# A change to a kernel

A Trainium2 kernel in raw Bass. Each change is traced through the code before it is run; then its result is given, and at the end why.

## The inputs

From the reference program:

~~~python
D_MODEL = 1024
BATCH = 1
SEQ = 256
DEPTH = 4
GRID_W = 64
CTX_LEN = 256
N_MIXERS = 3
N_CONV_LAYERS = (DEPTH + 2) // 3
N_SSM_LAYERS = (DEPTH + 1) // 3
N_ATTN_LAYERS = DEPTH // 3
DEEPNORM_ALPHA = (2 * DEPTH) ** 0.25
DEEPNORM_BETA = (8 * DEPTH) ** -0.25
LN_EPS = 1e-5
RMS_EPS = 1e-6
CONV_WIDTH = 31
SSM_D_INNER = 2 * D_MODEL
SSM_HEAD_DIM = 64
SSM_HEADS = SSM_D_INNER // SSM_HEAD_DIM
SSM_GROUPS = 8
SSM_HPG = SSM_HEADS // SSM_GROUPS
SSM_STATE = 128
SSM_CONV_WIDTH = 5
SSM_CHUNK = 128
SSM_BC = SSM_GROUPS * SSM_STATE
SSM_XBC = SSM_D_INNER + 2 * SSM_BC
SSM_IN = SSM_D_INNER + SSM_XBC + 2 * SSM_HEADS
ATTN_HEAD_DIM = 64
ATTN_HEADS = D_MODEL // ATTN_HEAD_DIM
ATTN_KV_HEADS = 4
ATTN_Q_PER_KV = ATTN_HEADS // ATTN_KV_HEADS
ATTN_QKV = (ATTN_HEADS + 2 * ATTN_KV_HEADS) * ATTN_HEAD_DIM
ATTN_BLOCK = 128
ROPE_THETA = 10000.0
FFN_HIDDEN = -(-8 * D_MODEL // (3 * 256)) * 256
F32 = jnp.float32
kernel_name = "hybrid_conv_ssd_gqa_diffusion_trunk"
~~~

The reference program's inputs, by name, type and shape:

~~~text
x: float32 [1, 256, 1024]
c: float32 [1, 1024]
ctx: float32 [1, 256, 1024]
c_ctx: float32 [1024]
ada_w: float32 [4, 1024, 6144]
ada_b: float32 [4, 6144]
ln_mix_g: float32 [4, 1024]
ln_mix_b: float32 [4, 1024]
ln_ffn_g: float32 [4, 1024]
ln_ffn_b: float32 [4, 1024]
ffn_w1: float32 [4, 1024, 2816]
ffn_w3: float32 [4, 1024, 2816]
ffn_w2: float32 [4, 2816, 1024]
conv_pw1_w: float32 [2, 1024, 2048]
conv_pw1_b: float32 [2, 2048]
conv_dw_w: float32 [2, 31, 1024]
conv_dw_b: float32 [2, 1024]
conv_norm_g: float32 [2, 1024]
conv_norm_b: float32 [2, 1024]
conv_pw2_w: float32 [2, 1024, 1024]
conv_pw2_b: float32 [2, 1024]
ssm_in_w: float32 [1, 1024, 6208]
ssm_conv_w: float32 [1, 5, 4096]
ssm_conv_b: float32 [1, 4096]
ssm_a_log: float32 [1, 64]
ssm_dt_bias: float32 [1, 64]
ssm_d: float32 [1, 32]
ssm_norm_g: float32 [1, 2048]
ssm_out_w: float32 [1, 2048, 1024]
attn_qkv_w: float32 [1, 1024, 1536]
attn_q_norm: float32 [1, 64]
attn_k_norm: float32 [1, 64]
attn_out_w: float32 [1, 1024, 1024]
~~~

## The kernel

This version passes the check below. Parts that the changes do not touch are left out, as marked.

~~~python
from contextlib import ExitStack
import numpy as np
import concourse.bass as bass
from concourse import mybir
F32 = mybir.dt.float32
F32R = mybir.dt.float32r
ALU = mybir.AluOpType
ACT = mybir.ActivationFunctionType
P = 128
D = 1024
KT = D // P
SEG = 256
N = 2 * SEG
DEPTH = 4
MIX, FFN = 0, 1
ALPHA = (2 * DEPTH) ** 0.25
# ... lines 17 to 21 left out
HT = FH // P
FG = HT // 2
DI = 2 * D
GROUPS = 8
HPG = 4
HD = 64
CW = 5
XW = SEG + CW - 1
CH = 128
NC = N // CH
PE_TAPS = {0: 9, 3: 11}
CONV_LAYERS, SSM_LAYER, ATTN_LAYER = (0, 3), 1, 2
UNIT = 8 * P
CHUNKS = 6 * D // N
# ... lines 36 to 44 left out
OPERANDS = [((MIX, 0), 8), (("conv", 0), 8), ((FFN, 0), 8), ((MIX, 1), 8), (("ssm", 1), 16), ((FFN, 1), 8), ((MIX, 2), 8),
            (("attn", 2), 8), ((FFN, 2), 8), ((MIX, 3), 8), (("conv", 3), 8), ((FFN, 3), 8)]
X_BASE = {key: sum(n for _, n in OPERANDS[:i]) for i, (key, _) in enumerate(OPERANDS)}
def params():
    at, out = 0, {}
# ... lines 50 to 59 left out
PAR, NPAR = params()
CST = {"ident": 0, "mask_f": 128, "mask_b": 256, "sel": 384}
NCST = 386
ATT = {"rot": NCST, "headmean": NCST + 128, "cos": NCST + 256, "sin": NCST + 512}
NATT = 768
def program(nc, xT, condT, par_d, cst_d, adaw, wstream, out_d, layers=DEPTH):
    root = ExitStack()
    with root:
        def sb(name, shape, dt=F32, scope=root):
            return scope.enter_context(nc.sbuf_tensor(name, shape, dt))
# ... lines 70 to 78 left out
        cst = sb("cst_sb", [P, NCST])
# ... lines 80 to 86 left out
        act_tmp = sb("act_tmp", [P, 2, N])
# ... lines 88 to 92 left out
        bank = [root.enter_context(nc.psum_tensor(f"bank{i}", [P, N], F32)) for i in range(8)]
# ... lines 94 to 106 left out
        with ExitStack() as s:
            yall = sb("yall", [P, 16 * N], F32, s)
            with ExitStack() as s2:
                xc = sb("xc", [P, 2, 4, N], F32, s2)
                zs = sb("zs", [P, 2, N], F32, s2)
                xraw = sb("xraw", [P, 4, 2, XW], F32, s2)
                xdt = sb("xdt", [P, 2, NC, HPG * HD], F32, s2)
# ... lines 114 to 120 stand in the diff
                tg = sb("tg", [P, 4 * NC, 2, HPG], F32, s2)
                pick = sb("pick", [P, 2 * HPG, P], F32, s2)
                sconv = sb("sconv_g", [P, 4, CW + 1], F32, s2)
            with ExitStack() as s2:
                x2h = sb("x2h", [P, KT, N], F32R, s2)
                x2l = sb("x2l", [P, KT, N], F32R, s2)
                gsq = sb("gsq", [P, 2, 2, N], F32, s2)
                grs = sb("grs", [P, 2, N], F32, s2)
# ... lines 129 to 155 left out
        x_ready = sem("x_ready")
# ... lines 157 to 174 left out
        pair_free = {L: sem(f"pair_free{L}") for L in range(layers)}
        pair_done = {L: sem(f"pair_done{L}") for L in range(layers)}
        gate_done = {L: sem(f"gate_done{L}") for L in range(layers)}
        hid_ready = {L: sem(f"hid_ready{L}") for L in range(layers)}
# ... lines 179 to 184 left out
        dt_read = sem("dt_read")
        dt_neg = sem("dt_neg")
        dt_log = sem("dt_log")
        a_ready = sem("a_ready")
# ... lines 189 to 202 left out
        st_read = sem("st_read")
        pick_ready = sem("pick_ready")
        r_done = sem("r_done")
        seg_ready = sem("seg_ready")
        seg_exp = sem("seg_exp")
        e_ready = sem("e_ready")
        m_ready = sem("m_ready")
        ce_ready = sem("ce_ready")
        yh_done = sem("yh_done")
# ... lines 212 to 227 left out
        q_ready = sem("q_ready")
        sc_done = sem("sc_done")
        mx_ready = sem("mx_ready")
        ex_ready = sem("ex_ready")
        pr_ready = sem("pr_ready")
# ... lines 233 to 238 stand in the diff
        def segs(L):
            return (0, 1) if L < ATTN_LAYER else (1,)
        def first(L):
            return segs(L)[0] * SEG
        def tok(L):
            return slice(first(L), N)
# ... lines 245 to 247 left out
        def split_slot(n):
# ... lines 249 to 251 left out
            at = HT * SEG + (u - 2) * UNIT
            return hidh[:, at:at + UNIT], hidl[:, at:at + UNIT]
        def col(name, k, width=1):
            at = PAR[name][0]
            return par[:, at + k:at + k + width]
        def modc(L, m, k, c):
            at = (m * KT + k) * 2 + c
# ... lines 259 to 267 left out
        def _(sp):
            sp.dma_start(condraw[:, :, :], condT).then_inc(cond_landed, 16)
            for c in range(EARLY):
                sp.dma_start(ada_early[:, c, :, :], adaw[c, :, :, :]).then_inc(early_landed[c], 16)
                if c == 0:
                    sp.dma_start(cst[:, :], cst_d[:, 0:NCST]).then_inc(par_landed, 16)
# ... lines 274 to 310 left out
        def _(act):
            def load_ada(c, slot, used_before):
                if used_before is not None:
                    act.wait_ge(ada_used, used_before)
                act.dma_start(ada[:, slot, :, :], adaw[c, :, slot * 4:slot * 4 + 4, :]).then_inc(ada_landed[slot], 16)
# ... lines 316 to 335 left out
            def first_residual():
                for k in range(KT):
                    act.wait_ge(x_ready, k + 1)
                    for c in range(2):
                        t = slice(c * SEG, (c + 1) * SEG)
                        ins = act.activation(h[:, k, t], h[:, k, t], ACT.Identity, scale=ALPHA, bias=gbias[:, k, c:c + 1])
                    ins.then_inc(ah_ready, 1)
            def squares(kind, L, src, tiles):
                li = NORMS.index((kind, L))
                for m in tiles:
# ... lines 346 to 350 left out
                    act.activation(act_tmp[:, m % 2, tok(L)], src(m), ACT.Square).then_inc(sq_ready, 1)
            def inverse_deviation(kind, L):
                act.wait_ge(var_ready, NORMS.index((kind, L)) + 1)
                act.activation(rs[:, tok(L)], tmp[:, 1, tok(L)], ACT.Ln, bias=col("eps_ln", 0))
                act.drain()
                act.activation(rs[:, tok(L)], rs[:, tok(L)], ACT.Exp, scale=-0.5).then_inc(rstd_ready, 1)
            def post_norm(L, which, a, end):
# ... lines 358 to 363 stand in the diff
                high_parts(early, early + 1)
                squares(which, L, src, range(4, KT))
                inverse_deviation(which, L)
                final = which == FFN and L == layers - 1
                def next_residual(k):
                    act.wait_ge(x_ready, x0 + k + 1)
                    act.activation(h[:, k, tok(L)], h[:, k, tok(L)], ACT.Identity, scale=affine[:, 32 + k:33 + k],
                                   bias=affine[:, 40 + k:41 + k]).then_inc(ah_ready, 1)
                if final:
                    for k in range(KT):
                        act.wait_ge(u_ready, KT * li + k + 1)
                        act.activation(src(k), src(k), ACT.Identity, scale=col(f"ln_ffn_g{L}", k),
                                       bias=col(f"ln_ffn_b{L}", k)).then_inc(h_ready, 1)
                    return
                x0 = X_BASE[(FFN, L) if which == MIX else (MIX, L + 1)]
                for k in range(KT):
                    act.wait_ge(u_ready, KT * li + k + 1)
                    for c in segs(L):
                        t = slice(c * SEG, (c + 1) * SEG)
                        ins = act.activation(act_tmp[:, k % 2, t], h[:, k, t], ACT.Identity,
                                             scale=affine[:, 2 * k + c:2 * k + c + 1],
                                             bias=affine[:, 16 + 2 * k + c:17 + 2 * k + c])
                    ins.then_inc(xf_ready, 1)
# ... lines 387 to 393 left out
            def conv_mixer(L):
                j = CONV_LAYERS.index(L)
                act.preload_act_table_set("sigmoid_and_others")
                def pair(g, skip=0):
                    for c in range(skip, 3):
                        high_part(mix_base(L) + ring(mix_base(L)) + c, g)
                    for p in range(2):
# ... lines 401 to 405 left out
                        act.activation(act_tmp[:, p, tok(L)], bank[2 * p + 1][:, tok(L)], ACT.Sigmoid,
                                       bias=par[:, bass.ds(g * 2 + (PAR[f"pw1_b{j}"][0] + KT + p), 1)]
                                       ).then_inc(cgate_done[L], 1)
                    high_part(mix_base(L) + ring(mix_base(L)) + 3, g)
                    for p in range(2):
                        act.wait_ge(cpair_free[L], g * 2 + p + 3)
                        for i in range(PE_TAPS[L]):
                            w = par[:, bass.ds(g * (2 * (TAPS + 1)) + (p * (TAPS + 1) + PAR[f"dw{j}"][0] + i), 1)]
                            ins = act.activation(diag[:, p, i, :], cst[:, 0:P], ACT.Copy, scale=w)
                        ins.then_inc(diag_ready[L], 1)
# ... lines 416 to 439 left out
                    lead += 2
                post_norm(L, MIX, lead, ffn_base(L))
            def ffn(L):
                act.preload_act_table_set("silu_and_others")
# ... lines 444 to 453 stand in the diff
                    if L + 1 < layers:
                        load_ada(g + (c0 + 1), 0, g * 2 + (2 * c0 + 1))
                        load_ada(g + (c0 + 1), 1, g * 2 + (2 * c0 + 2))
                    high_part(ffn_base(L) + lead + 2, g)
# ... lines 458 to 480 left out
                act.activation(xc[:, par, r, :], tmp[:, r % 2, :], ACT.Silu).then_inc(xc_ready, 1)
            def ssm_group(it, gg):
                g = it * 2 + gg
                last = isinstance(it, int) and gg == 1
# ... lines 485 to 494 stand in the diff
                    r = role if last else (role - 2) % 6
                    ssm_project(it * 12 + (5 + 6 * gg + r), role)
                    high_part(base + r, it, 12)
                def silu(r):
                    if not last:
                        ssm_silu(g + 1, 1 - gg, r)
                unit(2)
                unit(3)
# ... lines 503 to 516 stand in the diff
                decay(7)
# ... lines 518 to 530 stand in the diff
                project(1)
                project(2)
                act.wait_ge(cum_ready, 1)
                for c in range(NC):
                    cols = slice(c * CH, (c + 1) * CH)
                    for rows, end in ((slice(0, 32), (c + 1) * CH - 1), (slice(32, 64), c * CH)):
                        ins = act.activation(t(7)[rows, cols], cum[rows, cols], ACT.Exp, scale=-1.0,
                                             bias=cum[rows, end:end + 1])
                ins.then_inc(w_ready, 1)
# ... lines 540 to 563 left out
                for g in range(GROUPS):
# ... lines 565 to 571 left out
                    act.activation(grs[:, g % 2, :], grs[:, g % 2, :], ACT.Exp, scale=-0.5).then_inc(grs_ready, 1)
# ... lines 573 to 575 left out
            def attn_mixer():
# ... lines 577 to 593 left out
                def head_scales(c0, src):
                    for e in range(2):
                        act.activation(act_tmp[:, e, :], src(e), ACT.Square).then_inc(hsq_ready, 1)
                    for e in range(2):
                        act.wait_ge(hms_done, c0 + e + 1)
                        act.activation(rsh[:, e, :], bank[4 + e][:, :], ACT.Ln, bias=col("eps_rms", 0))
                    act.drain()
                    for e in range(2):
                        act.activation(rsh[:, e, :], rsh[:, e, :], ACT.Exp, scale=-0.5).then_inc(hrs_ready, 1)
                    act.wait_ge(hn_ready, c0 + 2)
# ... lines 604 to 606 left out
                def numerators(t, s):
                    act.wait_ge(mx_ready, t + 1)
                    act.activation(prob[:, s % 4, :], bank[s % 4][:, :], ACT.Exp, scale=0.125,
                                   bias=asm_[:, s % 4, 1:2], accum_out=asm_[:, s % 4, 2:3]).then_inc(ex_ready, 1)
# ... lines 611 to 637 left out
        def _(pe):
# ... lines 639 to 660 left out
            def out_product(n0, L, operand):
                for s in range(2):
                    for ku in range(4):
# ... lines 664 to 666 left out
                        if operand == "attn":
                            pe.wait_ge(x_ready, X_BASE[operand, L] + KT)
# ... lines 669 to 673 left out
            def shift(L, which):
                pe.wait_ge(zsum_ready, 2 * L + which + 1)
                pe.matmul(bank[0][:, tok(L)], meanm[:, 1, :], part[0][:, tok(L)], start=True, stop=True
                          ).then_inc(shift_done, 1)
            def moments(L, which, late):
                i = 2 * L + which
                for j in (2, 3) if late else (0, 1):
                    if j:
# ... lines 682 to 684 left out
                        if j == 3:
                            mm.then_inc(delta_done, 1)
# ... lines 687 to 689 left out
            def conv_shift(L, src):
# ... lines 691 to 693 left out
                mm.then_inc(shift_done, 1)
            def conv_moments(L, src):
                li = NORMS.index(("conv", L))
                for m in range(KT):
                    pe.wait_ge(d_ready, KT * li + m + 1)
                    mm = pe.matmul(bank[1][:, tok(L)], meanm[:, 0, :], src(m), start=m == 0, stop=m == KT - 1)
                    if m == KT - 1:
                        mm.then_inc(delta_done, 1)
# ... lines 702 to 704 left out
            def ada_rows(c, b=4, early=False):
                for s in range(2):
                    if early:
                        pe.wait_ge(early_landed[c], 16)
                    else:
                        pe.wait_ge(ada_landed[s], c * 16 + (16 - 16 * EARLY))
                    for k in range(4):
                        w = ada_early[:, c, 4 * s + k, :] if early else ada[:, s, k, :]
                        mm = pe.matmul(bank[b][32 * k:32 * k + 32, :], cond[:, 4 * s + k, :], w,
                                       start=s == 0, stop=s == 1)
                    mm.then_inc(ada_used, 1)
            def ada_columns(c, b=5, at=0):
# ... lines 717 to 720 left out
                mm.then_inc(ada_col, 1)
            def conv_mixer(L):
# ... lines 723 to 731 left out
                def taps(g):
                    for p in range(2):
                        pe.wait_ge(diag_ready[L], g * 2 + p + 1)
                        for i in range(PE_TAPS[L]):
                            mm = pe.matmul(half(bank[4 + p][:, :])[:, segs(L)[0]:2, :], diag[:, p, i, :],
                                           vbuf[:, p, segs(L)[0]:2, i:i + SEG], start=i == 0, stop=i == PE_TAPS[L] - 1)
                        mm.then_inc(taps_done[L], 1)
# ... lines 739 to 757 left out
                taps(3)
                conv_moments(L, z)
                out_product(mix_base(L) + 16, L, "conv")
            def ffn(L):
# ... lines 762 to 778 stand in the diff
                    at = bass.ds(k * (N - first(L)), N - first(L))
                    return hidh[:, at], hidl[:, at]
                pe.wait_ge(pair_free[L], 2 + HT)
                for s in range(2):
                    if s == 1 and L + 1 < layers:
                        pe.wait_ge(mod_ready, CHUNKS * (L + 2))
# ... lines 785 to 802 left out
            def one_tile(q, slot, to, first=False):
                n = q + mix_base(SSM_LAYER)
                pe.wait_ge(split_ready, n + 1)
                for k in range(KT):
                    w = slice(k * P, (k + 1) * P)
                    if first:
                        pe.wait_ge(x_ready, X_BASE[MIX, SSM_LAYER] + k + 1)
                    for i, (a, b) in enumerate(((wh, xh), (wl, xh), (wh, xl))):
                        mm = pe.matmul(to[:, :], a[:, slot, w], b[:, k, :], start=k == 0 and i == 0,
                                       stop=k == KT - 1 and i == 2)
                mm.then_inc(split_free, 1)
            ORDER = ((0, 1, 2, 3), (1, 0, 3, 2))
            def ssm_group(it, gg):
# ... lines 816 to 818 left out
                ch = lambda c: slice(c * CH, (c + 1) * CH)
                ident = cst[:, 0:P]
                def unit(role):
                    if last and role > 1:
                        return
                    r = role if last else (role - 2) % 6
                    q = it * 12 + (5 + 6 * gg + r)
# ... lines 826 to 852 stand in the diff
                mm.then_inc(bt_done, 1)
                for c in range(NC):
                    for t in range(2):
                        at = (c % 2) * 2 * P + t * P
                        mm = pe.transpose(bank[4 + c // 2][:, at:at + P], x0[:, t, ch(c)], ident)
                mm.then_inc(xt_done, 1)
                for c in range(NC):
                    mm = pe.matmul(bank[3][:, ch(c)], B[:, ch(c)], C[:, ch(c)], start=True, stop=True)
                mm.then_inc(cb_done, 1)
                unit(2)
                pe.wait_ge(cb_read, g + 1)
                for d in range(2):
# ... lines 865 to 867 left out
                    for i in range(3):
                        to, at = STATES[3 * d + i]
                        mm = pe.matmul(bank[to][:, at * 256:at * 256 + 256], btok[:, ORDER[d][i], :],
                                       xw[:, ORDER[d][i], :], start=True, stop=True)
                    mm.then_inc(st_done, 1)
# ... lines 873 to 896 stand in the diff
                    if q == 2:
                        pe.wait_ge(dt_read, 1)
                    if q > 2:
                        pe.wait_ge(proj_read, q - 2)
                    one_tile(q, (mix_base(SSM_LAYER) + q) % 2, bank[(q + 1) % 2], q == 0)
                pe.wait_ge(rows_ready, 1)
                for q, src in enumerate((cum[0:64, :], t(0), t(7))):
                    for c in range(NC):
                        at = (q % 2) * 256 + c * 64
# ... lines 906 to 914 left out
                n0 = mix_base(SSM_LAYER) + 49
# ... lines 916 to 918 left out
                def group_square(g):
# ... lines 920 to 922 left out
                    for e in range(2):
                        mm = pe.matmul(bank[4 + g % 2][:, :], meanm[:, 0, :], gsq[:, g % 2, e, :], start=e == 0, stop=e == 1)
                    mm.then_inc(gsq_used, 1)
                group_square(0)
                for s in range(2):
                    for ku in range(8):
# ... lines 929 to 932 left out
                        pe.wait_ge(x_ready, X_BASE["ssm", SSM_LAYER] + 2 * ku + 2)
# ... lines 934 to 939 left out
            def attn_mixer():
# ... lines 941 to 956 left out
                mm.then_inc(vt_done, 1)
                pe.wait_ge(vt_read, 1)
                pe.wait_ge(att_landed, 16)
                def head_products(c0, rotated, cols):
                    for e in range(2):
                        pe.wait_ge(hsq_ready, c0 + e + 1)
                        pe.matmul(bank[4 + e][:, :], att[:, ATT["headmean"] - NCST:ATT["headmean"] - NCST + P], act_tmp[:, e, :],
                                  start=True, stop=True).then_inc(hms_done, 1)
                    for e in range(2):
                        pe.wait_ge(hn_ready, c0 + e + 1)
# ... lines 967 to 979 left out
                def steps(it, last):
                    for s in range(9):
# ... lines 982 to 986 left out
                        if s < 8:
# ... lines 988 to 991 left out
                            mm.then_inc(ptr_done, 1)
# ... lines 993 to 1022 left out
        def _(dve):
# ... lines 1024 to 1168 left out
            def conv_mixer(L):
# ... lines 1170 to 1177 left out
                def pair(g, last, counted):
# ... lines 1179 to 1208 left out
                    for p in range(2):
# ... lines 1210 to 1213 left out
                        if last:
                            ins.then_inc(d_ready, 1)
                        elif counted:
                            ins.then_inc(z_ready, 1)
# ... lines 1218 to 1222 left out
                if L == 0:
                    dve.wait_ge(ada_col, CHUNKS)
                    dve.tensor_tensor(mod[:, 0, 8 * EARLY:96], bank[7][:, 0:96 - 8 * EARLY],
                                      col("ada_b", 8 * EARLY, 96 - 8 * EARLY), ALU.add).then_inc(mod_ready, CHUNKS - EARLY)
                    finish_mod(0, (4,))
                    dve.memset(credit[:, 2:3], 0.0).then_inc(mod_done, 1)
                for m in range(KT + 1):
# ... lines 1230 to 1237 left out
                    if m:
                        dve.tensor_tensor(xl[:, m - 1, tok(L)], z(m - 1), xh[:, m - 1, tok(L)].bitcast(F32), ALU.subtract
                                          ).then_inc(x_ready, 1)
            def ffn(L):
                with dve.Fori(0, FG) as g:
                    if L + 1 < layers:
                        ada_to_sbuf(g + CHUNKS * (L + 1))
                    for p in range(2):
# ... lines 1246 to 1250 left out
                        dve.tensor_tensor(hidh[:, at], s, y, ALU.mult).then_inc(pair_free[L], 1)
# ... lines 1252 to 1260 left out
            def ssm_conv(g, r):
                if r == 0:
                    at = PAR["sconv"][0]
# ... lines 1264 to 1275 left out
                for tap in range(CW):
                    v, w = xraw[:, r, :, tap:tap + SEG], sconv[:, r, tap:tap + 1]
                    if tap == 0:
                        ins = dve.tensor_scalar(acc, v, w, sconv[:, r, CW:CW + 1], ALU.mult, ALU.add)
                    else:
                        dve.drain()
                        ins = dve.scalar_tensor_tensor(acc, v, w, acc, ALU.mult, ALU.add)
                ins.then_inc(conv_done, 1)
            ORDER = ((0, 1, 2, 3), (1, 0, 3, 2))
            def ssm_group(it, gg):
                g = it * 2 + gg
                last = isinstance(it, int) and gg == 1
                heads4 = lambda a: a.rearrange("p c (r f) -> p c r f", r=HPG)
                def wide(a, n):
# ... lines 1290 to 1299 stand in the diff
                dve.wait_ge(cb_done, g + 1)
                for d, mask in enumerate(("mask_f", "mask_b")):
                    m = cst[:, CST[mask]:CST[mask] + P].unsqueeze(1).broadcast_to([P, NC, P])
                    ins = dve.tensor_tensor(cbm[:, d, :].rearrange("p (c f) -> p c f", c=NC),
                                            bank[3][:, :].rearrange("p (c f) -> p c f", c=NC), m, ALU.mult)
                ins.then_inc(cb_read, 1)
                dve.drain()
                dve.wait_ge(xt_done, g + 1)
                def scaled_x(dst, q, d):
                    for b in range(2):
                        f = tg[:, q * NC + 2 * b:q * NC + 2 * b + 2, d, :]
                        ins = dve.tensor_tensor(heads4(dst[:, 2 * b:2 * b + 2, :]),
# ... lines 1312 to 1314 left out
                def states(d):
                    dve.wait_ge(st_done, g * 2 + d + 1)
                    for i in range(3):
                        to, at = STATES[3 * d + i]
                        new = bank[to][:, at * 256:at * 256 + 256]
                        if i == 0:
                            ins = dve.tensor_copy(hst[:, d, 0, :], new)
# ... lines 1322 to 1329 left out
                        ins = dve.tensor_tensor(hst[:, d, i, :], hst[:, d, i, :], new, ALU.add)
                    ins.then_inc(st_read, 1)
                scaled_x(xw, 2, 0).then_inc(xw_ready, 1)
                scaled_x(xdt[:, 0, :, :], 1, 0)
                scaled_x(xdt[:, 1, :, :], 1, 1)
                dve.wait_ge(st_done, g * 2 + 1)
                scaled_x(xw, 2, 1).then_inc(xw_ready, 1)
# ... lines 1337 to 1355 stand in the diff
                for n in range(9):
                    if n < 8:
                        exponent(n)
                    if n >= 1:
                        weigh(n - 1)
# ... lines 1361 to 1363 left out
                dve.wait_ge(yh_done, g * 8 + 8)
                dve.wait_ge(proj_read, g * 6 + (6 if last else 10))
                for t in range(2):
                    y = yall[:, bass.ds(g * (2 * N) + t * N, N)]
                    dve.scalar_tensor_tensor(y, xc[:, gg, 2 + t, :], par[:, bass.ds(g * 2 + (PAR["sskip"][0] + t), 1)],
                                             bank[6 + t][:, :], ALU.mult, ALU.add)
                dve.drain()
                for t in range(2):
# ... lines 1372 to 1385 stand in the diff
                dve.tensor_tensor(nx, nx, x, ALU.min).then_inc(dt_neg, 1)
                dve.wait_ge(dt_log, 1)
                dve.tensor_scalar(d1, e, 1.0, -1.0, ALU.add, ALU.add)
                dve.drain()
                dve.tensor_scalar(eq, d1, 0.0, None, ALU.is_equal)
                dve.drain()
                dve.tensor_tensor(d1, d1, eq, ALU.add)
# ... lines 1393 to 1399 left out
                dve.tensor_tensor(lg, lg, eq, ALU.add)
                dve.drain()
                dve.scalar_tensor_tensor(dt, x, 0.0, lg, ALU.max, ALU.add)
                dve.wait_ge(a_ready, 1)
                dve.drain()
                dve.tensor_scalar(nx, dt, a[:, 0:1], -1.0, ALU.mult, ALU.mult)
# ... lines 1406 to 1414 stand in the diff
                    for rows, end in ((slice(0, 32), (c + 1) * CH - 1), (slice(32, 64), c * CH)):
                        dve.tensor_scalar(diag[rows, c * 64:(c + 1) * 64], cst[rows, 0:64], cum[rows, end:end + 1],
                                          None, ALU.mult)
                ssm_conv(0, 0)
                dve.wait_ge(w_ready, 1)
                dve.tensor_tensor(w, w, dt, ALU.mult)
                dve.drain()
                dve.memset(credit[:, 2:3], 0.0).then_inc(rows_ready, 1)
                ssm_conv(0, 1)
                ssm_conv(0, 2)
                dve.wait_ge(toks_done, 1)
                dve.tensor_copy(tokq[:, 0:2, :, :], bank[2][:, :].rearrange("p (q c h) -> p q c h", q=2, c=NC))
                dve.tensor_copy(tokq[:, 2, :, :], bank[3][:, 0:256].rearrange("p (c h) -> p c h", c=NC)
# ... lines 1428 to 1435 left out
                for g in range(GROUPS):
# ... lines 1437 to 1445 left out
                    for e in range(2):
                        k = 2 * g + e
                        a, b = (xh, xl) if k < KT else (x2h, x2l)
                        dve.tensor_tensor(b[:, k % KT, :], f32[:, e, :], a[:, k % KT, :].bitcast(F32), ALU.subtract
                                          ).then_inc(x_ready, 1)
                    dve.memset(credit[:, 2:3], 0.0).then_inc(grs_used, 1)
            def attn_mixer():
                dve.wait_ge(att_landed, 16)
                dve.wait_ge(vt_done, 1)
                for b in range(2):
                    ins = dve.tensor_copy(vtok[:, 2 * b:2 * b + 2, :], bank[6 + b][:, :].rearrange("p (c f) -> p c f", c=2))
                ins.then_inc(vt_read, 1)
                cos, sin = (att[:, ATT[n] - NCST:ATT[n] - NCST + SEG].unsqueeze(1) for n in ("cos", "sin"))
                def rotary(c0, gain, src, blocks):
                    t = slice(N - blocks * SEG, N)
                    wide = lambda a: a.rearrange("p (b t) -> p b t", b=blocks)
                    c, s_ = (a.broadcast_to([P, blocks, SEG]) for a in (cos, sin))
                    for e in range(2):
                        dve.wait_ge(hrs_ready, c0 + e + 1)
# ... lines 1465 to 1467 left out
                    for e in range(2):
                        dve.wait_ge(rot_done, c0 + e + 1)
# ... lines 1470 to 1479 left out
                def next_q(it, a):
                    dve.tensor_copy(qcur[:, a, :], q[:, bass.ds(it * SEG + 4 * a * SEG, SEG)]).then_inc(q_ready, 1)
# ... lines 1482 to 1494 left out
                def output(it, a):
# ... lines 1496 to 1500 left out
                    dve.tensor_tensor(xl[:, k, SEG:N], tmp[:, a:a + 1, SEG:N], xh[:, k, SEG:N].bitcast(F32),
                                      ALU.subtract).then_inc(x_ready, 1)
# ... lines 1503 to 1534 left out
            for L in range(layers):
# ... lines 1536 to 1546 left out
                n0 = ffn_base(L) + 4 * FG
                post_norm(L, FFN, [n0 + FG - 1, n0 + 2 * FG - 1])
def tiles(w):
    w = np.asarray(w)
    if w.shape[1] % P:
        w = np.concatenate([w, np.zeros((w.shape[0], P - w.shape[1] % P), w.dtype)], axis=1)
    return w.reshape(w.shape[0] // P, P, w.shape[1] // P, P).transpose(0, 2, 1, 3)
def head_order():
    heads = [8 * (j // 4) + j % 4 + 4 * e for j in range(8) for e in range(2)]
    return np.concatenate([np.arange(HD) + HD * x for x in heads])
def weight_units(i, layers=DEPTH):
# ... lines 1558 to 1561 left out
    def groups(a, b, offset, n):
        for g in range(n):
            pick = [(a, 2 * g), (b, offset + 2 * g), (a, 2 * g + 1), (b, offset + 2 * g + 1)]
# ... lines 1565 to 1569 left out
                units.append([t[2 * ku + kk, 4 * s + m] for kk in range(2) for m in range(4)])
    for L in range(layers):
        if L in CONV_LAYERS:
            j = CONV_LAYERS.index(L)
            t = tiles(i["conv_pw1_w"][j])
# ... lines 1575 to 1581 stand in the diff
                    order += [2 * g, 2 * g + 1] if g >= 0 else []
            units += [[t[k, m] for k in range(KT)] for m in order]
            sweeps(tiles(i["ssm_out_w"][0]), 8)
        if L == ATTN_LAYER:
            w = np.asarray(i["attn_qkv_w"][0])
            kv = HD * 4
            w = np.concatenate([w[:, D + kv:], w[:, D:D + kv], w[:, :D][:, head_order()]], axis=1)
            t = tiles(w)
# ... lines 1590 to 1601 left out
def small_parameters(i):
    out = np.zeros((P, NPAR), np.float32)
    def put(name, a):
        at, width = PAR[name]
        a = np.asarray(a)
        out[:a.shape[0], at:at + width] = a
    def columns(v):
        return np.asarray(v).reshape(-1, P).T
    for L in range(DEPTH):
# ... lines 1611 to 1613 left out
    for j in range(2):
        put(f"pw1_b{j}", columns(i["conv_pw1_b"][j]))
        dw = np.concatenate([np.asarray(i["conv_dw_w"][j]), np.asarray(i["conv_dw_b"][j])[None]])
        put(f"dw{j}", dw.reshape(TAPS + 1, KT, P).transpose(2, 1, 0).reshape(P, -1))
        put(f"cn_g{j}", columns(i["conv_norm_g"][j]))
        put(f"cn_b{j}", columns(i["conv_norm_b"][j]))
        put(f"pw2_b{j}", columns(i["conv_pw2_b"][j]))
    put("ada_b", np.repeat(np.asarray(i["ada_b"]).reshape(DEPTH * 48, P).T, 2, axis=1))
    conv = np.concatenate([np.asarray(i["ssm_conv_w"][0]), np.asarray(i["ssm_conv_b"])])
# ... lines 1623 to 1630 stand in the diff
    put("eps_rms", np.full((P, 1), RMS_EPS, np.float32))
    put("one", np.ones((P, 1), np.float32))
    return out
def constants():
    c = np.zeros((P, NCST + NATT), np.float32)
    r = np.arange(P)
    c[:, 0:128] = np.eye(P)
# ... lines 1638 to 1651 left out
def laid_out(i, layers=DEPTH):
# ... lines 1653 to 1673 left out
~~~

## The check

Each version is built for the chip and then run in the instruction-level simulator with its race detector on. The run must end, and the outputs must be finite and agree with the reference within bounds. A version can fail by a data race, a semaphore race, a deadlock, NaN or inf, wrong values, a read of memory that it has not written, or a refusal by the build. The simulator fills memory that was never written with NaN and refuses most reads of bytes that still belong to an earlier tile.

## Change 1, to the kernel above

~~~diff
--- before.py
+++ after.py
@@ -114,7 +114,7 @@
                 xw = sb("xw", [P, NC, HPG * HD], F32, s2)
                 btok = sb("btok", [P, NC, P], F32, s2)
                 cbm = sb("cbm", [P, 2, N], F32, s2)
-                seg = sb("seg", [P, 3, N], F32, s2)
+                seg = sb("seg", [P, 4, N], F32, s2)
                 hst = sb("hst", [P, 2, 3, HPG * HD], F32, s2)
                 cum = sb("cum", [P, N], F32, s2)
                 tokq = sb("tokq", [P, 4, NC, 64], F32, s2)
@@ -233,6 +233,9 @@
         ptr_done = sem("ptr_done")
         pt_ready = sem("pt_ready")
         pv_done = sem("pv_done")
+        R_BANKS = (2, 4, 5, 3)
+        def head_of(n):
+            return n // 4 * 2 + n % 2, n // 2 % 2
         STATES = ((6, 0), (6, 1), (7, 0), (3, 0), (3, 1), (7, 1))
         def unit_done(n):
             return 2 + n + 1
@@ -358,6 +361,9 @@
                 li = NORMS.index((which, L))
                 src = lambda m: h[:, m, tok(L)]
                 act.preload_act_table_set("natural_log_exp_and_others")
+                if which == MIX and 0 < L < layers - 1:
+                    load_ada(CHUNKS * (L + 1), 0, 2 * CHUNKS * (L + 1))
+                    load_ada(CHUNKS * (L + 1), 1, None)
                 early = end if end <= WIDE else end + 2
                 high_parts(a, early)
                 squares(which, L, src, range(4))
@@ -444,10 +450,6 @@
                 lead = ring(ffn_base(L))
                 if L + 1 < layers:
                     c0 = CHUNKS * (L + 1)
-                    if L > 0:
-                        act.wait_ge(x_ready, X_BASE[FFN, L] + 1)
-                        load_ada(c0, 0, None)
-                        load_ada(c0, 1, None)
                 def group(g, skip=0):
                     for c in range(skip, 2):
                         high_part(ffn_base(L) + lead + c, g)
@@ -485,10 +487,10 @@
                 base = mix_base(SSM_LAYER) + 7 + 6 * gg
                 def decay(n):
                     act.wait_ge(seg_ready, g * 8 + n + 1)
-                    act.activation(seg[:, n % 3, :], seg[:, n % 3, :], ACT.Exp).then_inc(seg_exp, 1)
+                    act.activation(seg[:, n % 4, :], seg[:, n % 4, :], ACT.Exp).then_inc(seg_exp, 1)
                     if n >= 2:
                         act.wait_ge(yh_done, g * 8 + n - 1)
-                    act.activation(act_tmp[:, n % 2, :], bank[(2, 4, 5)[n % 3]][:, :], ACT.Exp).then_inc(e_ready, 1)
+                    act.activation(act_tmp[:, n % 2, :], bank[R_BANKS[n % 4]][:, :], ACT.Exp).then_inc(e_ready, 1)
                 def unit(role):
                     if last and role > 1:
                         return
@@ -503,14 +505,14 @@
                 decay(0)
                 decay(1)
                 unit(4)
+                decay(2)
                 silu(0)
                 silu(1)
-                decay(2)
                 decay(3)
                 unit(5)
                 decay(4)
+                silu(2)
                 decay(5)
-                silu(2)
                 unit(0)
                 silu(3)
                 decay(6)
@@ -518,13 +520,13 @@
                 unit(1)
             def ssm_mixer():
                 b = mix_base(SSM_LAYER)
-                t = lambda i: yall[0:64, i * N:(i + 1) * N]
+                t = lambda i: yall[:, i * N:(i + 1) * N]
                 high_part(b + 2)
                 act.wait_ge(dt_neg, 1)
                 act.activation(t(2), t(1), ACT.Exp)
                 act.drain()
-                act.activation(t(3), t(2), ACT.Ln, bias=col("one", 0)[0:64, :]).then_inc(dt_log, 1)
-                act.activation(t(9)[:, 0:1], col("a_log", 0)[0:64, :], ACT.Exp).then_inc(a_ready, 1)
+                act.activation(t(3), t(2), ACT.Ln, bias=col("one", 0)).then_inc(dt_log, 1)
+                act.activation(t(9)[:, 0:1], col("a_log", 0), ACT.Exp).then_inc(a_ready, 1)
                 def project(q):
                     ssm_project(q, q + 1)
                     high_part(b + q + 2)
@@ -762,17 +764,17 @@
                 def before(t):
                     if t % 2 == 0:
                         pe.wait_ge(pair_free[L], g * 2 + t // 2 + 1)
+                if L + 1 < layers:
+                    ada_rows(CHUNKS * (L + 1))
                 with pe.Fori(0, FG) as g:
                     for ku in range(4):
                         four_tiles(g * 4 + (ffn_base(L) + ku), ffn_base(L) + ku, x_tiles(tok(L), ku), bank[0:4], tok(L),
                                    ku == 0, ku == 3, [None, pair_done[L], None], before if ku == 0 else None,
                                    X_BASE[FFN, L] + 2 * ku)
-                        if L + 1 < layers and ku == 1:
-                            ada_rows(g + CHUNKS * (L + 1))
                     if L + 1 < layers:
                         ada_columns(g + CHUNKS * (L + 1))
+                        ada_rows(g + (CHUNKS * (L + 1) + 1))
                 if L + 1 < layers:
-                    ada_rows(CHUNKS * (L + 1) + FG)
                     ada_columns(CHUNKS * (L + 1) + FG)
                 n0 = ffn_base(L) + 4 * FG
                 def hid(k):
@@ -826,27 +828,34 @@
                     pe.wait_ge(proj_read, it * 12 + (3 + 6 * gg + r))
                     one_tile(q, (mix_base(SSM_LAYER) + 5 + 6 * gg + r) % 2, bank[r % 2])
                 def broadcast(n):
-                    if n >= 3:
-                        pe.wait_ge(seg_ready, g * 8 + n - 2)
-                        pe.wait_ge(e_ready, g * 8 + n - 2)
-                    pe.matmul(bank[(2, 4, 5)[n % 3]][:, :], pick[0:64, (n % 2) * HPG + n // 2, :], cum[0:64, :],
+                    r, d = head_of(n)
+                    rows = slice(64 * (n % 2), 64 * (n % 2) + 64)
+                    if n >= 4:
+                        pe.wait_ge(seg_ready, g * 8 + n - 3)
+                        pe.wait_ge(e_ready, g * 8 + n - 3)
+                    pe.matmul(bank[R_BANKS[n % 4]][:, :], pick[rows, d * HPG + r, :], cum[rows, :],
                               start=True, stop=True).then_inc(r_done, 1)
-                def head(n):
-                    r, d = divmod(n, 2)
-                    pe.wait_ge(m_ready, g * 8 + n + 1)
-                    pe.wait_ge(ce_ready, g * 8 + n + 1)
-                    if n == 0:
-                        pe.wait_ge(st_read, g * 2 + 2)
-                    y = bank[6 + r // 2][64 * (r % 2):64 * (r % 2) + 64, :]
-                    f = slice(r * HD, (r + 1) * HD)
+                def heads(n0):
+                    for n in (n0, n0 + 1):
+                        pe.wait_ge(m_ready, g * 8 + n + 1)
+                        pe.wait_ge(ce_ready, g * 8 + n + 1)
+                    d = head_of(n0)[1]
                     for c in range(NC):
-                        mm = pe.matmul(y[:, ch(c)], xdt[:, d, c, f], seg[:, n % 3, ch(c)], start=d == 0 and c == 0,
-                                       stop=d == 1 and c == ORDER[1][0], skip_group_check=True)
                         at = ORDER[d].index(c)
-                        if at:
-                            mm = pe.matmul(y[:, ch(c)], hst[:, d, at - 1, f], act_tmp[:, n % 2, ch(c)], start=False,
-                                           stop=d == 1, skip_group_check=True)
-                    mm.then_inc(yh_done, 1)
+                        for n in (n0, n0 + 1):
+                            r = head_of(n)[0]
+                            y = bank[6 + r // 2][64 * (r % 2):64 * (r % 2) + 64, :]
+                            mm = pe.matmul(y[:, ch(c)], xdt[:, d, c, r * HD:(r + 1) * HD], seg[:, n % 4, ch(c)],
+                                           start=d == 0 and c == 0, stop=d == 1 and at == 0, skip_group_check=True)
+                            if c == NC - 1 and not at:
+                                mm.then_inc(yh_done, 1)
+                        for n in (n0, n0 + 1) if at else ():
+                            r = head_of(n)[0]
+                            y = bank[6 + r // 2][64 * (r % 2):64 * (r % 2) + 64, :]
+                            mm = pe.matmul(y[:, ch(c)], hst[:, d, at - 1, r * HD:(r + 1) * HD],
+                                           act_tmp[:, n % 2, ch(c)], start=False, stop=d == 1, skip_group_check=True)
+                            if c == NC - 1:
+                                mm.then_inc(yh_done, 1)
                 pe.wait_ge(xc_ready, g * 4 + 4)
                 for c in range(NC):
                     mm = pe.transpose(bank[2][:, ch(c)], B[:, ch(c)], ident)
@@ -873,24 +882,21 @@
                 pe.wait_ge(pick_ready, g + 1)
                 broadcast(0)
                 broadcast(1)
+                pe.wait_ge(st_read, g * 2 + 2)
                 broadcast(2)
+                broadcast(3)
                 unit(4)
-                head(0)
-                broadcast(3)
-                head(1)
+                heads(0)
                 broadcast(4)
+                broadcast(5)
                 unit(5)
-                head(2)
-                broadcast(5)
-                head(3)
+                heads(2)
                 broadcast(6)
+                broadcast(7)
                 unit(0)
-                head(4)
-                broadcast(7)
-                head(5)
+                heads(4)
                 unit(1)
-                head(6)
-                head(7)
+                heads(6)
             def ssm_mixer():
                 t = lambda i: yall[0:64, i * N:(i + 1) * N]
                 for q in range(5):
@@ -1290,10 +1296,11 @@
                     shape = list(a.shape)
                     return a.unsqueeze(len(shape)).broadcast_to(shape + [n])
                 for d in range(2):
-                    dve.tensor_copy(tg[:, :, d, :], tokq[:, :, :, :].rearrange("p q c h -> p (q c) h")
+                    for rows in (slice(0, 64), slice(64, P)):
+                        dve.tensor_copy(pick[rows, d * HPG:(d + 1) * HPG, :],
+                                        wide(cst[rows, bass.ds(g * HPG + (d * 32 + rows.start), HPG)], P))
+                    ins = dve.tensor_copy(tg[:, :, d, :], tokq[:, :, :, :].rearrange("p q c h -> p (q c) h")
                                     [:, :, bass.ds(g * HPG + d * 32, HPG)])
-                    ins = dve.tensor_copy(pick[0:64, d * HPG:(d + 1) * HPG, :],
-                                          wide(cst[0:64, bass.ds(g * HPG + d * 32, HPG)], P))
                 ins.then_inc(pick_ready, 1)
                 dve.wait_ge(bt_done, g + 1)
                 dve.tensor_copy(btok[:, :, :], bank[2][:, :].rearrange("p (c f) -> p c f", c=NC))
@@ -1337,19 +1344,19 @@
                 states(0)
                 states(1)
                 def exponent(n):
-                    r, d = divmod(n, 2)
+                    r, d = head_of(n)
                     dve.wait_ge(r_done, g * 8 + n + 1)
-                    if n >= 3:
-                        dve.wait_ge(yh_done, g * 8 + n - 2)
+                    if n >= 4:
+                        dve.wait_ge(yh_done, g * 8 + n - 3)
                     for c in range(NC):
                         cols = slice(c * CH, (c + 1) * CH)
-                        ins = dve.tensor_scalar(seg[:, n % 3, cols], bank[(2, 4, 5)[n % 3]][:, cols],
+                        ins = dve.tensor_scalar(seg[:, n % 4, cols], bank[R_BANKS[n % 4]][:, cols],
                                                 tg[:, c, d, r:r + 1], 0.0, ALU.subtract, ALU.min)
                     ins.then_inc(seg_ready, 1)
                 def weigh(n):
-                    d = n % 2
+                    d = head_of(n)[1]
                     dve.wait_ge(seg_exp, g * 8 + n + 1)
-                    dve.tensor_tensor(seg[:, n % 3, :], seg[:, n % 3, :], cbm[:, d, :], ALU.mult).then_inc(m_ready, 1)
+                    dve.tensor_tensor(seg[:, n % 4, :], seg[:, n % 4, :], cbm[:, d, :], ALU.mult).then_inc(m_ready, 1)
                     dve.wait_ge(e_ready, g * 8 + n + 1)
                     dve.tensor_tensor(act_tmp[:, n % 2, :], act_tmp[:, n % 2, :], xc[:, gg, 1, :], ALU.mult
                                       ).then_inc(ce_ready, 1)
@@ -1372,14 +1379,14 @@
                     y = yall[:, bass.ds(g * (2 * N) + t * N, N)]
                     dve.tensor_tensor(y, y, zs[:, t, :], ALU.mult).then_inc(yg_ready, 1)
             def ssm_mixer():
-                t = lambda i: yall[0:64, i * N:(i + 1) * N]
+                t = lambda i: yall[:, i * N:(i + 1) * N]
                 x, nx, e, lg, d1, eq, w, ones, a, diag = (t(i) for i in (4, 1, 2, 3, 5, 6, 7, 8, 9, 10))
                 dt = t(0)
                 dve.memset(xraw[:, :, :, 0:2], 0.0)
                 dve.memset(xraw[:, :, :, 2 + SEG:XW], 0.0)
                 dve.memset(ones, 1.0)
                 dve.wait_ge(split_free, unit_done(mix_base(SSM_LAYER)))
-                dve.tensor_scalar(x, bank[1][0:64, :], col("dt_b", 0)[0:64, :], None, ALU.add).then_inc(dt_read, 1)
+                dve.tensor_scalar(x, bank[1][:, :], col("dt_b", 0), None, ALU.add).then_inc(dt_read, 1)
                 dve.drain()
                 dve.tensor_scalar(nx, x, -1.0, None, ALU.mult)
                 dve.drain()
@@ -1406,9 +1413,11 @@
                 dve.drain()
                 for c in range(NC):
                     cols = slice(c * CH, (c + 1) * CH)
-                    dve.tensor_tensor_scan(cum[0:32, cols], ones[0:32, 0:CH], nx[0:32, cols], 0.0, ALU.mult, ALU.add)
-                    ins = dve.tensor_tensor_scan(cum[32:64, cols][:, ::-1], ones[32:64, 0:CH], nx[32:64, cols][:, ::-1],
-                                                 0.0, ALU.mult, ALU.add)
+                    for f in (slice(0, 32), slice(64, 96)):
+                        dve.tensor_tensor_scan(cum[f, cols], ones[f, 0:CH], nx[f, cols], 0.0, ALU.mult, ALU.add)
+                    for r in (slice(32, 64), slice(96, P)):
+                        dve.tensor_tensor_scan(cum[r, cols][:, ::-1], ones[r, 0:CH], nx[r, cols][:, ::-1], 0.0,
+                                               ALU.mult, ALU.add)
                 dve.drain()
                 dve.memset(credit[:, 2:3], 0.0).then_inc(cum_ready, 1)
                 for c in range(NC):
@@ -1575,7 +1584,8 @@
             groups(t, t, KT, 4)
             sweeps(tiles(i["conv_pw2_w"][j]), 4)
         if L == SSM_LAYER:
-            t = tiles(i["ssm_in_w"][0])
+            w = np.asarray(i["ssm_in_w"][0])
+            t = tiles(np.concatenate([w, w[:, -64:]], axis=1))
             order = [48]
             for g in range(-1, GROUPS):
                     order += [33 + g, 41 + g, 18 + 2 * g, 19 + 2 * g] if g + 1 < GROUPS else []
@@ -1623,8 +1633,8 @@
     put("sconv", conv.reshape(CW + 1, 32, P).transpose(2, 1, 0).reshape(P, -1))
     put("snorm", columns(i["ssm_norm_g"][0]))
     put("sskip", columns(np.repeat(np.asarray(i["ssm_d"][0]), HD)))
-    put("dt_b", np.asarray(i["ssm_dt_bias"][0])[:, None])
-    put("a_log", np.asarray(i["ssm_a_log"][0])[:, None])
+    put("dt_b", np.tile(np.asarray(i["ssm_dt_bias"][0]), 2)[:, None])
+    put("a_log", np.tile(np.asarray(i["ssm_a_log"][0]), 2)[:, None])
     qk = [np.tile(np.asarray(i[f"attn_{n}_norm"][0]), 2)[:, None] for n in "kq"]
     put("qk_g", np.concatenate([qk[0]] * 2 + [qk[1]] * 8, axis=1))
     put("eps_ln", np.full((P, 1), LN_EPS, np.float32))
~~~

### Trace

1. The hunks, in order.
- `seg` goes from 3 to 4 slots, 2 KiB more per partition.
- New `R_BANKS = (2, 4, 5, 3)` and `head_of`.
- `post_norm` on ACT gains two `load_ada` calls for L = 1, 2; `ffn` on ACT loses them and an `x_ready` wait.
- `decay` uses n % 4, and the order of decay and silu changes.
- `t` on ACT and DVE widens to 128 rows.
- PE `ffn` issues `ada_rows` before its loop and at the end of each trip (bank 4).
- `broadcast` uses both row halves; `heads` handles pairs; the PE schedule changes.
- DVE `pick` fills both halves, and `pick_ready` moves to the `tg` copy. `exponent` and `weigh` use 4 slots.
- The scans cover 128 rows. The weight tile, `dt_b` and `a_log` are duplicated.

2. Head order. n = 0..7 gives (r,d) = (0,0),(1,0),(0,1),(1,1),(2,0),(3,0),(2,1),(3,1). Each pair shares d, and r = 0,1 then 2,3. Exponent, weigh, broadcast and heads all use `head_of`, so they agree.

3. Does bank 3 hold live data when `broadcast(3)` writes it? It carries the CB product and STATES entries (3,0) and (3,1). PE waits `st_read, g * 2 + 2` before `broadcast(2)`, and DVE increments that after `states(1)`. CB was read earlier on DVE. In the next group bank 3 is rewritten after `heads(6)`, which waited `m_ready` and `ce_ready` at g*8+8; those follow `seg_exp` 8 and `e_ready` 8. Closed.

4. Slot reuse. `broadcast(4)` writes bank 2 after `seg_ready` 1 and `e_ready` 1, so both readers are done. `exponent(4)` writes seg slot 0 after `yh_done` 1, and `exponent(7)` writes slot 3 after `yh_done` 4. `decay(2)` rewrites act_tmp 0 after `yh_done` 1. Does an increment mean that its head is finished? For d=0, c=3 has at=3, so the second loop increments once per head on its last matmul. For d=1, ORDER[1].index(3)=2, so the same branch fires. Two increments per pair, eight per group; the `not at` branch never fires. The skill's TensorE page has MATMULs completing in program order. Closed.

5. Accumulation flags. `start` is true only at d=0, c=0. Heads 0 and 1 write bank 6 at partitions 0-63 and 64-127. The Trainium skill's PSUM page clears bits per bank and written quadrant, so the second start leaves the first head's bits alone. Columns c=1..3 then find clear bits and overwrite. Heads 2 and 3 come with start false and accumulate. Bank 7 is the same for r=2,3. Stops: d=1 at at=0 (c=1), otherwise on the hst product. STATES in 6 and 7 were read under the moved `st_read`. Closed.

6. Can the new order wait for ever? PE: broadcasts 0, 1, then `st_read`; DVE runs `states(1)` before `exponent(0)`, so that is met. `heads(0)` needs `weigh(1)`, which follows `exponent(2)`; broadcasts 2 and 3 are already issued. `decay(2)` and `decay(3)` need `yh_done` 1 and 2, from `heads(0)`. `heads(2)` needs `weigh(3)`, behind `exponent(4)`, whose broadcast precedes `heads(2)` and needs only head 0 consumed. `heads(4)` needs `weigh(5)`, behind `exponent(6)`; `broadcast(6)` follows `heads(2)` and `exponent(6)` needs `yh_done` 3. `weigh(6)` needs `decay(6)`, which needs `yh_done` 5 from `heads(4)`; `weigh(7)` then frees `heads(6)`. The ring closes for the last group too.

7. The silu moves: `silu(2)` now precedes `decay(5)`. If the conv of r=2 stood on DVE after `weigh(5)`, ACT and DVE would block each other. Its position is in the left-out lines after `weigh(n - 1)`. The old order required conv 0 and 1 before DVE's `weigh(2)` and conv 3 before `weigh(6)`; an even spacing puts conv 2 near n=4, before the danger. Not proven, so some risk stays open.

8. Row halves. `broadcast(1)` reads pick[64:128] and cum[64:128]. DVE fills pick from cst column g*4+d*32+64, the identity at row 64+d*32+4g+j, matching the duplicated cum row. cum rows 64-95 scan forward and 96-127 backward, each with ones and nx starting in the same quadrant. Both operands of the matmul start at 64. Adjacent broadcasts from different row tiles go to different banks, as the PSUM page demands. `pick_ready` on the later `tg` copy still follows every pick copy, since the VectorE queue is strict FIFO. Overwriting pick in the next group comes after DVE's `yh_done` g*8+8 wait.

9. Source of rows 64-127. SSM_IN = 2048 + 4096 + 64 = 6208, which is 48 tiles plus 64 columns. Appending `w[:, -64:]` gives 6272 = 49 tiles, and tile 48 carries the dt columns twice. `one_tile` writes bank 1 in full. `dt_b` and `a_log` hold 128 entries; "one" already has P rows. nx, dt and cum are therefore real in both halves.

10. Is any widened operand unwritten? `w` is t(7), now 128 rows. ACT writes only `t(7)[rows, cols]` for rows 0:32 and 32:64, while DVE does `dve.tensor_tensor(w, w, dt, ALU.mult)` over all 128. Rows 64-127 have no printed writer in this mixer. Who consumes the result? PE's own `t` stays `yall[0:64, ...]`, so the tokens take only rows 0-63; diag is also confined to 0-63. No output value depends on it, and yall is rewritten later by y.

11. Correction of scope for step 10: the read can still trip on NaN fill. yall is in a nested scope, so its addresses can be reused from other scopes. Layer 0's conv and FFN have run, and hidh is a large buffer (at least HT*N words, about 44 KiB) written on all partitions in FFN 0. With yall of 32 KiB and over 60 KiB more in the SSM scope, overlap with hidh or conv buffers at 14 to 16 KiB into yall is likely, so the bytes would be finite leftovers. The allocation lines are left out. This is the one clear flaw; its effect depends on them.

12. Ada loads. CHUNKS = 12. At L=1 chunk 24 waits `ada_used` ≥ 48: chunks 0..23 give two each, all issued by FFN 0's last trip (g=10 does chunk 23). Slot 1 is covered by the same wait. At L=2 the wait is 72, with chunk 35 done in FFN 1. In the loop, ACT loads chunk g+c0+1 after `ada_used` 2(g+c0)+1 and +2, met by the pre-loop or previous rows. Nothing circular.

13. Bank 4. Pre-loop `ada_rows` now comes before the FFN `x_ready` wait. PE has passed `dsum_ready` in `moments`, after the mixer's result in bank 4 was consumed. Later `ada_rows(g+1)` follows `ada_columns(g)`, which needs DVE's copy of bank 4. Whether the moments use bank 4 is left out; the printed shift and conv moments use banks 0 and 1. Chunk totals remain 12 per layer. Whether ada shares memory with mixer buffers is also unseen.

14. Weighing. The handshakes, slots, flags and duplicated rows hold. The riskiest new access is the full-row read of `w`; it is harmless to values by PE's `yall[0:64, ...]`, and only a NaN left in never-written bytes could fail it. The conv position and the unseen allocations are lesser risks. The forecast is a pass.

Verdict before the run: it passes the check (chance of passing: 77 in 100).

### Result

The version read memory that it had not written, or went out of bounds.

~~~text
RuntimeError: Attempt to read data for sbuf tensor yall (id: 35) accessed memory that's potentially conflicting with
  - hidh (line 69, 
~~~

## Trying a fix

Steps 10 and 11 found it: `dve.tensor_tensor(w, w, dt, ALU.mult)` reads rows 64-127 of `t(7)`, which no printed line writes. The message names `yall` as read and `hidh` as owner of those bytes. PE takes rows 0-63 only, so limiting the multiply suffices.

~~~diff
--- before.py
+++ after.py
@@ -1427,5 +1427,5 @@
                 ssm_conv(0, 0)
                 dve.wait_ge(w_ready, 1)
-                dve.tensor_tensor(w, w, dt, ALU.mult)
+                dve.tensor_tensor(w[0:64, :], w[0:64, :], dt[0:64, :], ALU.mult)
                 dve.drain()
                 dve.memset(credit[:, 2:3], 0.0).then_inc(rows_ready, 1)
~~~

ACT writes rows 0-31 and 32-63 of `t(7)` in every chunk before `w_ready`, so the narrowed multiply reads only written bytes. The other printed widened operands have full-row writers. No count or space total changes. The stopped run never reached the new head order, the place of `silu(2)` or the earlier `load_ada` calls at layer 1, and their left-out partners keep some risk. A pass is the likelier result. Chance of passing: 84 in 100.

The patched version passed the check.

The run confirms that the read of `t(7)` was the fault and that what follows it passes; the patched version was not run on a chip. The patch cures it and gives up only an unused product. "no printed line writes" is too wide: `y = yall[:, bass.ds(g * (2 * N) + t * N, N)]` covers those rows later. `diag`, `t(10)`, has no "full-row" writer before `y` either, only rows 0-63, and until then no printed DVE line reads it.

## Why change 1 failed

The deciding rule comes from the stated check: most reads of bytes that still belong to an earlier tile are refused, this multiply's among them, whether or not a result depends on them. Before the change the DVE view `t` was `yall[0:64, ...]`, so the same multiply text covered exactly the rows that ACT writes; widening the view stretched the read without touching the line.

On a chip, by the code, the extra rows would be leftovers multiplied lane by lane; VectorE lanes are independent along partitions, so rows 0 to 63 stay right and the upper product has no printed reader. Likely only the checker objects (not run).

The trace in hindsight. Step 10 found the read and its missing writer: "Rows 64-127 have no printed writer in this mixer." Step 11 then went wrong: overlap with `hidh` was judged to make the bytes "finite leftovers", as if NaN were the only danger. The stated check fails the version in either case, whether the bytes were never written or were left by `hidh`. Step 14 repeated the error with "only a NaN left in never-written bytes could fail it". No allocation line was needed to decide it.

Step 7's even spacing of the convolutions was a guess; the patched version keeps that order and runs to its end.

To carry over. When a view shared by many operands is widened, list each operand's writer and check that it covers the new rows before the first read; most reads of rows left by an earlier tensor fail this check even if no result depends on them.
